# A change to a kernel

A Trainium2 kernel in raw Bass. Each change is traced through the code before it is run; then its result is given, and at the end why.

## The inputs

From the reference program:

~~~python
D_MODEL = 1024
BATCH = 1
SEQ = 256
DEPTH = 2
GRID_W = 64
CTX_LEN = 256
N_EVEN = (DEPTH + 1) // 2
N_ODD = DEPTH // 2
EPS = 1e-6
N_MOD = 6
GROUP_DIM = 64
HY_WIDTH = 3 * D_MODEL // 4
FN_WIDTH = D_MODEL - HY_WIDTH
FN_GROUPS = FN_WIDTH // GROUP_DIM
EVEN_IN = 3 * HY_WIDTH + FN_WIDTH
HY_EMB_DIM = 33
HY_FILTER_HIDDEN = 64
HY_DECAY_TARGET = 1e-2
HY_FAST_DECAY_PCT = 0.3
HY_SLOW_DECAY_PCT = 1.5
D_FF = ((8 * D_MODEL // 3 + 255) // 256) * 256
HEAD_DIM = 64
N_Q_HEADS = (D_MODEL // 2) // HEAD_DIM
N_KV_HEADS = 2
Q_PER_KV = N_Q_HEADS // N_KV_HEADS
ATT_WIDTH = N_Q_HEADS * HEAD_DIM
KV_WIDTH = N_KV_HEADS * HEAD_DIM
SC_WIDTH = D_MODEL - ATT_WIDTH
ODD_IN = ATT_WIDTH + 2 * KV_WIDTH + 3 * SC_WIDTH
WINDOW = 128
BLOCK = 128
ROPE_BASE = 10000.0
N_EXPERTS = 8
TOP_K = 2
D_FF_EXPERT = 7 * D_MODEL // 2
NEG_INF = -1e30
kernel_name = "hybrid_hyena_fnet_shortconv_swa_moe_dit"
~~~

The reference program's inputs, by name, type and shape:

~~~text
x: float32 [1, 256, 1024]
c: float32 [1, 1024]
ctx: float32 [1, 256, 1024]
c_ctx: float32 [1024]
e_ada_w: float32 [1, 1024, 6144]
e_ada_b: float32 [1, 6144]
e_norm1: float32 [1, 1024]
e_norm2: float32 [1, 1024]
e_w_in: float32 [1, 1024, 2560]
e_hy_short: float32 [1, 3, 2304]
e_hy_w1: float32 [1, 33, 64]
e_hy_b1: float32 [1, 64]
e_hy_freq: float32 [1, 64]
e_hy_w2: float32 [1, 64, 64]
e_hy_b2: float32 [1, 64]
e_hy_w3: float32 [1, 64, 1536]
e_hy_skip: float32 [1, 768]
e_w_out: float32 [1, 1024, 1024]
e_ffn_wg: float32 [1, 1024, 2816]
e_ffn_wu: float32 [1, 1024, 2816]
e_ffn_wd: float32 [1, 2816, 1024]
o_ada_w: float32 [1, 1024, 6144]
o_ada_b: float32 [1, 6144]
o_norm1: float32 [1, 1024]
o_norm2: float32 [1, 1024]
o_w_in: float32 [1, 1024, 2304]
o_q_norm: float32 [1, 64]
o_k_norm: float32 [1, 64]
o_sink: float32 [1, 8]
o_sc_conv: float32 [1, 3, 512]
o_w_out: float32 [1, 1024, 1024]
o_router_w: float32 [1, 1024, 8]
o_router_b: float32 [1, 8]
o_moe_wg: float32 [1, 8, 1024, 3584]
o_moe_wu: float32 [1, 8, 1024, 3584]
o_moe_wd: float32 [1, 8, 3584, 1024]
~~~

## The kernel

This version passes the check below. Parts that the changes do not touch are left out, as marked.

~~~python
from contextlib import ExitStack
import numpy as np
import concourse.bass as bass
from concourse import mybir
F32 = mybir.dt.float32
F32R = mybir.dt.float32r
I32 = mybir.dt.int32
ACT = mybir.ActivationFunctionType
ALU = mybir.AluOpType
AX = mybir.AxisListType
P = 128
D = 1024
KT = D // P
L = 256
T = 2 * L
EPS = 1e-6
HY = 768
HT = HY // P
HALF = HY // 2
FF_PAIRS = 2816 // 256
NEXP = 8
CHUNK = 512
NCH = 3584 // CHUNK
ROUND_BLOCKS = 6 * NCH
OVER = 3
NTAB = NEXP + OVER + 1
RAW = 6
SPLIT = 3
BLK = 2048
POOL_SLOT = 5
ADA_BLOCKS = 48
WIN, WOUT, FFN = 10, 4, 6 * FF_PAIRS
OWIN, OWOUT = 9, 4
J_WIN = 0
J_WOUT = J_WIN + WIN
J_FFN = J_WOUT + WOUT
J_OWIN = J_FFN + FFN
J_OWOUT = J_OWIN + OWIN
J_MOE = J_OWOUT + OWOUT
WIN_TILES = [18, 19] + [s + 2 * i + a for i in range(3) for s in (6, 12, 0) for a in range(2)]
OWIN_TILES = [4, 5, 0, 1, 2, 3] + [6 + s + i for i in range(4) for s in (4, 8, 0)]
VEC = {}
def _columns():
    at = 0
    for name, n in (("e_ada_b", 48), ("o_ada_b", 48), ("e_norm1", 8), ("e_norm2", 8), ("o_norm1", 8),
                    ("o_norm2", 8), ("short", 54), ("skip", 6), ("b1", 1), ("freq", 1), ("b2", 1),
                    ("q_norm", 1), ("k_norm", 1), ("sc", 12), ("sink", 8), ("router_b", 8), ("cond", 16)):
        VEC[name] = slice(at, at + n)
        at += n
    return at
NVEC = _columns()
HEADS = [h for i in range(4) for h in (i, i + 4)]
ROUND = 1.5 * 2 ** 23
TURN = (6.28125, float(2 * np.pi - 6.28125))
def gate_block(c):
    return 6 * c - 2 if c else 0
def down_block(c):
    return 6 * c + 8 if c < NCH - 1 else ROUND_BLOCKS - 2
class Steps:
    def __init__(self, engine, sem):
        self.engine, self.sem, self.n = engine, sem, 0
    def step(self, instruction):
        instruction.then_inc(self.sem, 1)
        self.n += 1
        self.engine.wait_ge(self.sem, self.n)
def block_at(j, turn=0, per=0):
    b = ADA_BLOCKS + j
    uses = b // RAW + 1
    return b % RAW, (uses + turn * (per // RAW) if per else uses)
def build(nc, a, out):
    ctx = ExitStack()
    with ctx:
        def sb(name, shape, dt=F32, where=ctx):
            return where.enter_context(nc.sbuf_tensor(name, shape, dt))
        def sem(name):
            return ctx.enter_context(nc.semaphore(name))
        raw = sb("raw", [P, RAW, BLK])
# ... lines 78 to 81 left out
        vec = sb("vec", [P, NVEC])
        ident = sb("ident", [P, P])
        mean = sb("mean", [P, P])
        emod = sb("emod", [P, 48, 2])
        omod = sb("omod", [P, 48, 2])
        gain = sb("gain", [P, 4, KT, 2])
        scond = sb("scond", [P, 16])
# ... lines 89 to 123 left out
        rstd = sb("rstd", [P, T], where=norm)
        ffn = ExitStack()
        facc = sb("facc", [P, KT, T], where=ffn)
        ahi = sb("ahi", [P, 2, T], F32R, where=ffn)
        alo = sb("alo", [P, 2, T], F32R, where=ffn)
        sil = sb("sil", [P, 2, T], where=ffn)
        ffn.close()
        odd = ExitStack()
        qt = sb("qt", [P, 4, L], where=odd)
        kpad = sb("kpad", [P, 2, T], where=odd)
        vpad = sb("vpad", [P, 4, 2, P], where=odd)
        ysc = sb("ysc", [P, 4, L], where=odd)
        mask = sb("mask", [P, 2, L], where=odd)
# ... lines 137 to 199 left out
        ps = [ctx.enter_context(nc.psum_tensor(f"ps{i}", [P, 512], F32)) for i in range(8)]
        raw_loaded = [sem(f"raw_loaded{i}") for i in range(RAW)]
        raw_free = [sem(f"raw_free{i}") for i in range(RAW)]
# ... lines 203 to 211 left out
        c_mask = sem("c_mask")
        c_moe = sem("c_moe")
        c_iota = sem("c_iota")
        setup = sem("setup")
        zeroed = sem("zeroed")
        silu_c = sem("silu_c")
        mods = sem("mods")
        f_ps = sem("f_ps")
        f_arg = sem("f_arg")
        f_sin = sem("f_sin")
        f_taps = sem("f_taps")
        f_abs = sem("f_abs")
        f_k = sem("f_k")
# ... lines 225 to 245 left out
        m_ready = sem("m_ready")
        x_ps = sem("x_ps")
        x_prod = sem("x_prod")
        x_spec = sem("x_spec")
        skips = sem("skips")
        o_ps = sem("o_ps")
        res_done = sem("res_done")
        ff_silu = sem("ff_silu")
        ff_a = sem("ff_a")
        ff_hi = sem("ff_hi")
        ff_lo = sem("ff_lo")
        ff_d = sem("ff_d")
        ff_added = sem("ff_added")
        q_ps = sem("q_ps")
# ... lines 260 to 306 left out
        def oin_free(n):
            if n < 6:
                return (v_copy, 1) if n == 1 else (q_raw, max(n, 1))
            return (s_gc, s_hx, s_y)[(n - 6) % 3], (n - 6) // 3 + 1
        def col(name, i=0, n=1):
            at = VEC[name].start + i
            return vec[:, at:at + n]
        def half(ap):
            return ap.rearrange("p (s t) -> p s t", s=2)
        def split_block(j):
            return whi[:, j % SPLIT, :], wlo[:, j % SPLIT, :]
        @block.sync
        def _(sp):
            def load(slot, uses, src, n=BLK):
                if not (isinstance(uses, int) and uses == 1):
                    sp.wait_ge(raw_free[slot], uses - 1)
                sp.dma_start(raw[:, slot, 0:n], src).then_inc(raw_loaded[slot], 16)
            def at(src, i):
                return src[bass.ds(i, 1)].rearrange("a p n -> p (a n)")
            for s in range(RAW):
                load(s, 1, a["w_ada"][s])
            with sp.Fori(1, ADA_BLOCKS // RAW) as r:
                for s in range(RAW):
                    load(s, r + 1, at(a["w_ada"], r * RAW + s))
            for j in range(WIN):
                load(*block_at(J_WIN + j), a["w_in"][j])
            for j in range(WOUT):
                load(*block_at(J_WOUT + j), a["w_out"][j])
            with sp.Fori(0, FF_PAIRS) as r:
                for s in range(6):
                    load(*block_at(J_FFN + s, r, 6), at(a["w_ffn"], r * 6 + s), BLK // 2)
            for j in range(OWIN):
                load(*block_at(J_OWIN + j), a["w_oin"][j])
            for j in range(OWOUT):
                load(*block_at(J_OWOUT + j), a["w_oout"][j])
            def round_of(r, expert):
                for i in range(ROUND_BLOCKS):
                    load(*block_at(J_MOE + i, r, ROUND_BLOCKS), at(a["w_moe"], expert * ROUND_BLOCKS + i))
            with sp.Fori(0, NEXP) as r:
                round_of(r, r)
            sp.wait_ge(r_tab, 1)
            crowded = sp.value_load(infoi[0:1, 0:1], min_val=0, max_val=OVER)
            with sp.Fori(NEXP, NEXP + OVER) as r:
                with sp.If(r < crowded + NEXP):
                    round_of(r, sp.value_load(infoi[0:1, bass.ds(r - (NEXP - 1), 1)], min_val=0, max_val=NEXP - 1))
            sp.wait_ge(y_done, KT)
            sp.dma_start(out.rearrange("(k p) t -> p k t", p=P), res[:, :, 0:L]).then_inc(stored, 16)
            sp.wait_ge(stored, 16)
        @block.tensor
        def _(pe):
            mm = nc.tensor.matmul
            def wait_block(j, turn=0, per=0):
                slot, uses = block_at(j, turn, per)
                pe.wait_ge(raw_free[slot], uses)
            def three(dst, w, x, start, stop):
                mm(dst, w[0], x[0], start=start, stop=False)
                mm(dst, w[0], x[1], start=False, stop=False)
                return mm(dst, w[1], x[0], start=False, stop=stop)
            def hidden(k, n):
                return hhi[:, k, 0:n], hlo[:, k, 0:n]
            def weights(j, at):
                return whi[:, j % SPLIT, at:at + P], wlo[:, j % SPLIT, at:at + P]
            def modulation(r0, r1, bank=7, first=0):
                with pe.Fori(r0, r1) as r:
                    for s in range(RAW):
                        pe.wait_ge(raw_loaded[s], (r + 1) * 16)
                        for q in range(2):
                            dst = ps[bank][:, bass.ds(r * 24 + ((s * 2 + q) * 2 - first * 24), 2)]
                            for k in range(KT):
                                m = mm(dst, raw[:, s, k * 256 + q * P:k * 256 + q * P + P],
                                       scond[:, 2 * k:2 * k + 2], start=(k == 0), stop=(k == KT - 1))
                        m.then_inc(raw_free[s], 1)
            def filter_taps(h):
                pe.wait_ge(f_sin, 2)
                if h:
                    pe.wait_ge(f_taps, 1)
                for t in range(2):
                    for side in range(2):
                        m = mm(ps[2 * side + t][:, 0:HALF], sred[:, t * P:(t + 1) * P],
                               w3[:, side * HY + h * HALF:side * HY + (h + 1) * HALF], start=True, stop=True)
                m.then_inc(f_ps, 1)
            def filter_spectrum(h):
                pe.wait_ge(f_taps, h + 1)
                tiles = ((dft, 0, hs), (dft2, P, hs), (dft, P, hs), (dft2, 0, hd), (dft, 3 * P, hd))
                for m_, (table, at, src) in enumerate(tiles):
                    n = 5 * h + m_
                    if n >= 2:
                        pe.wait_ge(f_kcopy, n - 1)
                    for k in range(2):
                        m = mm(ps[4 + n % 2][:, 0:HALF], table[:, k, at:at + P], src[:, k, :],
                               start=(k == 0), stop=(k == 1))
                    m.then_inc(f_k, 1)
                pe.wait_ge(f_abs, h + 1)
                for c in range(3):
                    for i, src in enumerate((hf, hf, hb, hb)):
                        m = mm(ps[6][:, 3 * h + c:3 * h + c + 1], src[:, i % 2, c * P:(c + 1) * P], ones[:],
                               start=(i == 0), stop=(i == 3))
                m.then_inc(f_l1, 1)
            pe.wait_ge(c_filt, 16 * 6)
            mm(ps[0][0:64, 0:L], w12[0:33, 0:64], zt[:], start=True, stop=True).then_inc(f_ps, 1)
            pe.wait_ge(silu_c, 1)
            modulation(0, 1)
            pe.wait_ge(f_sin, 1)
            mm(ps[1][0:64, 0:L], w12[0:64, 64:128], sred[:], start=True, stop=True).then_inc(f_ps, 1)
            modulation(1, 2)
            filter_taps(0)
            modulation(2, 3)
            pe.wait_ge(setup, 1)
            filter_spectrum(0)
            filter_taps(1)
            modulation(3, 4)
            filter_spectrum(1)
            def norm_mean(n, s, width):
                pe.wait_ge(n_sum, 7 * n + 7)
                if n == 0:
                    pe.wait_ge(f_il1, 1)
                mm(ps[6][:, 0:width], mean[:], s[:, 0:width], start=True, stop=True).then_inc(n_mean, 1)
            norm_mean(0, ssum0, T)
            modulation(4, 8, 3, 4)
            def transpose_u(c):
                pe.wait_ge(u_made, c + 1)
                if c >= 2:
                    pe.wait_ge(ut_copy, c - 1)
                for s in range(4):
                    m = nc.tensor.transpose(ps[4 + c % 2][:, s * P:(s + 1) * P], u[:, c, s * P:(s + 1) * P], ident[:])
                m.then_inc(ut_ps, 1)
            for n in range(2 * WIN):
                j, q = n // 2, n % 2
                if q == 0:
                    wait_block(J_WIN + j)
                if n >= 4:
                    pe.wait_ge(w_free, n - 3)
                if n == 3:
                    pe.wait_ge(mods, 1)
                for k in range(KT):
                    if n == 0:
                        pe.wait_ge(n_ready, k + 1)
                    m = three(ps[n % 4][:], weights(J_WIN + j, k * 256 + q * P), hidden(k, T), k == 0, k == KT - 1)
                m.then_inc(used if q else w_ps, 1)
                if n >= 9 and (n - 9) % 6 == 0:
# ... lines 447 to 469 left out
            def forward(i):
                if i >= 2:
                    pe.wait_ge(x_prod, i - 1)
                for part in range(4):
                    for k in range(2):
                        m = mm(half(ps[2 * (i % 2) + part // 2][:, (part % 2) * 256:(part % 2) * 256 + 256]),
                               dft[:, k, part * P:(part + 1) * P], tok[:, :, k, i * P:(i + 1) * P],
                               start=(k == 0), stop=(k == 1))
                m.then_inc(x_ps, 1)
            def backward(i):
# ... lines 480 to 484 left out
                else:
                    pe.wait_ge(m_ready, i + 1)
                for s in range(2):
                    for part in range(4):
# ... lines 489 to 497 left out
            def project_out(j0, order, width, ready):
                for n in range(KT):
# ... lines 500 to 504 left out
                    for i, k in enumerate(order):
                        if n == 0:
                            pe.wait_ge(m_ready, ready[1][i])
                        m = three(ps[n % 4][:, 0:width], weights(j0 + j, k * 256 + q * P), hidden(k, width),
                                  i == 0, i == KT - 1)
                    m.then_inc(used if q else o_ps, 1)
            project_out(J_WOUT, (6, 7, 0, 1, 2, 3, 4, 5), T, (0, range(1, 9)))
            norm_mean(1, ssum, T)
            def ffn_in(first, bank, free, turn, pair, per):
                for h in range(2):
                    j = first + h
                    wait_block(j, turn, per)
                    if h == 0 and free is not None:
                        pe.wait_ge(free, 2 * pair)
                    for q in range(2):
                        for kk in range(4):
                            k = 4 * h + kk
                            if free is None and bank == 0 and q == 0:
                                pe.wait_ge(n_ready, 8 + k + 1)
                            m = three(ps[bank + q][:], weights(j, kk * 256 + q * P), hidden(k, T),
                                      k == 0, k == KT - 1)
                    m.then_inc(used, 1)
            def ffn_down(first, turn, pair, per):
                wait_block(first, turn, per)
                wait_block(first + 1, turn, per)
                pe.wait_ge(ff_lo, 2 * pair + 2)
                for d in range(KT):
                    pe.wait_ge(ff_added, 8 * pair + d + 1)
                    m0 = three(ps[4 + d % 4][:], weights(first, d * P), (ahi[:, 0], alo[:, 0]), True, False)
                    m = three(ps[4 + d % 4][:], weights(first + 1, d * P), (ahi[:, 1], alo[:, 1]), False, True)
                    if d == KT - 1:
                        m0.then_inc(used, 1)
                    m.then_inc(used if d == KT - 1 else ff_d, 1)
            ffn_in(J_FFN, 0, None, 0, 0, 0)
            ffn_in(J_FFN + 2, 2, None, 0, 0, 0)
            with pe.Fori(0, FF_PAIRS - 1) as r:
                ffn_in(J_FFN + 4, 0, ff_silu, r, r + 1, 6)
                ffn_down(J_FFN + 6, r, r, 6)
                ffn_in(J_FFN + 8, 2, ff_a, r, r + 1, 6)
            ffn_down(J_FFN + FFN - 2, 0, FF_PAIRS - 1, 0)
            norm_mean(2, ssum, T)
            def qk_square(y):
                pe.wait_ge(q_sq, 1 if y == 0 else 1 + 2 * y)
                if y == 0:
                    pe.wait_ge(c_odd, 48)
                if y == 1:
                    pe.wait_ge(v_done, 1)
                if y == 2:
                    pe.wait_ge(q_root, 1)
                mm(ps[4 + y % 2][:], bd64[:], qsq[:, y], start=True, stop=True).then_inc(q_ms, 1)
            def qk_rotate(y):
                pe.wait_ge(q_n, y + 1)
                if y == 2:
                    pe.wait_ge(q_done, 1)
                mm(ps[6 + y % 2][:], rot[:], qn[:, y], start=True, stop=True).then_inc(q_rot, 1)
            def transpose_v():
                pe.wait_ge(v_copy, 1)
                for s in range(4):
                    m = nc.tensor.transpose(ps[5][:, s * P:(s + 1) * P], vt[:, s * P:(s + 1) * P], ident[:])
                m.then_inc(v_ps, 1)
# ... lines 565 to 591 left out
            for b in range(2):
                for x in range(8):
# ... lines 594 to 600 left out
                    mm(ps[x % 4][:], qt[:, head % 4, b * P:(b + 1) * P], kpad[:, head // 4, :],
                       start=True, stop=True).then_inc(a_s, 1)
                for x in range(9):
                    g = 8 * b + x
# ... lines 605 to 643 left out
            mm(ps[7][:, 16:24], tri[:, 1], sel[:, 0], start=True, stop=False)
            mm(ps[7][:, 16:24], tri[:, 1], sel[:, 1], start=False, stop=True).then_inc(r_pos, 1)
            def gather(h, made):
                pe.wait_ge(hot_made, made)
                for kk in range(4):
                    k = 4 * h + kk
                    for i in range(4):
                        src = hklo if i % 2 else hkhi
                        m = mm(ps[7][:, kk * P:(kk + 1) * P], src[:, i // 2, k * P:(k + 1) * P], hot[:, i // 2],
                               start=(i == 0), stop=(i == 3))
                m.then_inc(misc, 1)
            def scatter(q):
                for kk in range(2):
                    k = 2 * q + kk
                    mm(ps[7][:, kk * L:(kk + 1) * L], yhi[:, k * P:(k + 1) * P], hott[:], start=True, stop=False)
                    m = mm(ps[7][:, kk * L:(kk + 1) * L], ylo[:, k * P:(k + 1) * P], hott[:], start=False, stop=True)
                m.then_inc(misc, 1)
# ... lines 661 to 664 left out
            def round_of(r):
                def block_wait(i):
                    wait_block(J_MOE + i, r, ROUND_BLOCKS)
                    return J_MOE + i
                def rhs(j, at):
                    return whi[:, j % SPLIT, at:at + CHUNK], wlo[:, j % SPLIT, at:at + CHUNK]
                def chunk_in(c, first, bank):
                    for h in range(2):
                        j = block_wait(first + h)
                        for kk in range(4):
                            k = 4 * h + kk
                            w = rhs(j, kk * CHUNK)
                            mm(ps[bank][:], ghi[:, k], w[0], start=(k == 0), stop=False)
                            mm(ps[bank][:], ghi[:, k], w[1], start=False, stop=False)
                            m = mm(ps[bank][:], glo[:, k], w[0], start=False, stop=(k == KT - 1))
                        m.then_inc(used, 1)
                def gate(c):
                    if c == 0:
                        pe.wait_ge(misc_free, 7 * r + 2)
                    pe.wait_ge(e_a, NCH * r + (max(c - 1, 0) + 1))
                    chunk_in(c, gate_block(c), c % 2)
                def up(c):
                    chunk_in(c, gate_block(c) + 2, 2 + c % 2)
                def turn(c):
                    pe.wait_ge(e_a, NCH * r + (c + 2))
                    pe.wait_ge(e_lo, NCH * r + (c + 1))
                    for i in range(4):
                        m = nc.tensor.transpose(ps[6][:, i * P:(i + 1) * P], am[:, i * P:(i + 1) * P], ident[:])
                    m.then_inc(e_t, 1)
# ... lines 694 to 706 left out
                def spare(i):
                    pe.wait_ge(misc_free, 2 + 7 * r + i)
# ... lines 709 to 746 left out
        def _(act):
            def copy(dst, src, scale=1.0):
                return nc.scalar.activation(dst, src, ACT.Copy, scale=scale)
            def split(j, turn=0, per=0, n=BLK):
                slot, uses = block_at(j, turn, per)
                act.wait_ge(raw_loaded[slot], uses * 16)
                if per or j >= SPLIT:
                    act.wait_ge(used, turn * per + (j - SPLIT + 1) if per else j - SPLIT + 1)
                copy(whi[:, j % SPLIT, 0:n], raw[:, slot, 0:n]).then_inc(hi_made, 1)
            done = [0]
            def until(j_end):
                while done[0] < j_end:
                    j = done[0]
                    split(j, n=BLK // 2 if J_FFN <= j < J_OWIN else BLK)
                    done[0] += 1
# ... lines 762 to 806 left out
                def copy_u(c):
                    act.wait_ge(ut_ps, c + 1)
                    copy(utok[:, :, c * P:(c + 1) * P],
                         ps[4 + c % 2][:].rearrange("p (s c) -> p s c", s=4)).then_inc(ut_copy, 1)
# ... lines 811 to 833 left out
            def silu(turn):
                for q in range(2):
                    act.wait_ge(ff_lo, turn)
                    nc.scalar.activation(sil[:, q], ps[q][:], ACT.Silu).then_inc(ff_silu, 1)
            def split_a(turn):
                for q in range(2):
                    act.wait_ge(ff_a, turn + q + 1)
                    copy(ahi[:, q], sil[:, q]).then_inc(ff_hi, 1)
# ... lines 842 to 857 left out
            def qk_root(y):
                act.wait_ge(q_ms, y + 1)
                act.wait_ge(q_n, y) if y else None
                nc.scalar.activation(rr[:], ps[4 + y % 2][:], ACT.Sqrt, bias=eps[:]).then_inc(q_root, 1)
            for n in range(2 * OWIN):
                until(min(J_OWIN + n // 2 + 3, J_MOE))
# ... lines 864 to 871 left out
                elif n < 6:
                    y, at = n // 2, (n % 2) * L
                    nc.scalar.activation(qsq[:, y, at:at + L], src[:, 0:L], ACT.Square).then_inc(q_sq, 1)
                    copy(qraw[:, y, at:at + L], src[:, 0:L]).then_inc(q_raw, 1)
                elif (n - 6) % 3 == 0:
                    if n > 6:
# ... lines 878 to 916 left out
            def split_gathered(h, count, gathered):
                act.wait_ge(misc, count)
                copy(ghi[:, 4 * h:4 * h + 4, :], ps[7][:].rearrange("p (k c) -> p k c", k=4)).then_inc(g_hi, 1)
            split_gathered(0, 1, 0)
            split_gathered(1, 2, 0)
            def result_hi():
                for n in range(2):
                    nc.scalar.activation(yhi[:, n * CHUNK:(n + 1) * CHUNK], ps[4 + n][:], ACT.Identity,
                                         scale=wslot[:]).then_inc(e_yhi, 1)
# ... lines 926 to 929 left out
                def chunk_hi(c):
                    act.wait_ge(e_t, NCH * r + c + 1)
                    copy(athi[:], ps[6][:].rearrange("p (k c) -> p k c", k=4)).then_inc(e_hi, 1)
# ... lines 933 to 962 left out
        def _(dve):
            vv = nc.vector
            own = Steps(dve, dve_s)
            def split(j, turn=0, per=0, n=BLK):
                slot, uses = block_at(j, turn, per)
                if slot == POOL_SLOT:
                    return
                dve.wait_ge(hi_made, turn * per + (j + 1) if per else j + 1)
                vv.tensor_tensor(wlo[:, j % SPLIT, 0:n], raw[:, slot, 0:n], whi[:, j % SPLIT, 0:n].bitcast(F32),
                                 ALU.subtract).then_inc(raw_free[slot], 1)
            done = [0]
            def until(j_end):
                while done[0] < j_end:
                    j = done[0]
                    split(j, n=BLK // 2 if J_FFN <= j < J_OWIN else BLK)
                    done[0] += 1
# ... lines 979 to 999 left out
                own.step(m)
                own.step(vv.memset(hb[0:1, 0, :], 0.0))
                vv.tensor_tensor(hs[:], hf[:], hb[:], ALU.add)
                vv.tensor_tensor(hd[:], hf[:], hb[:], ALU.subtract).then_inc(f_taps, 1)
            dve.wait_ge(f_l1, 2)
            vv.reciprocal(il1[:], ps[6][:, 0:HT]).then_inc(f_il1, 1)
            def modulations(mod, bank, bias, norms, g, done=None):
                dst = mod[:]
                own.step(vv.tensor_tensor(dst, ps[bank][:, 0:96].rearrange("p (t c) -> p t c", c=2),
                                          col(bias, 0, 48).unsqueeze(2).to_broadcast([P, 48, 2]), ALU.add))
                for i in range(2):
                    m = vv.scalar_tensor_tensor(out=gain[:, g + i], in0=mod[:, 8 + 24 * i:16 + 24 * i, :], scalar=1.0,
                                                in1=col(norms[i], 0, 8).unsqueeze(2).to_broadcast([P, 8, 2]),
                                                op0=ALU.add, op1=ALU.mult)
                if done is None:
                    own.step(m)
                else:
                    m.then_inc(done, 1)
            def norm_dve(n, src, sqb, rs, width, mod, shift, full=None):
                dve.wait_ge(n_root, n + 1)
                own.step(vv.reciprocal(rs[:, 0:width], rs[:, 0:width]))
                def lo(d):
                    dve.wait_ge(n_hi, 8 * n + d + 1)
                    h = sqb[:, d % 2, 0:width] if full is None else full[:, d, :]
                    vv.tensor_tensor(hlo[:, d, 0:width], h, hhi[:, d, 0:width].bitcast(F32),
                                     ALU.subtract).then_inc(n_ready, 1)
                for d in range(KT):
                    h = sqb[:, d % 2, 0:width] if full is None else full[:, d, :]
                    if d >= 2:
                        dve.wait_ge(n_ready, 8 * n + d - 1)
                    own.step(vv.tensor_tensor(h, src[:, d, 0:width], rs[:, 0:width], ALU.mult))
                    for s in range(width // L):
                        m = vv.tensor_scalar(h[:, s * L:(s + 1) * L], h[:, s * L:(s + 1) * L], gain[:, n, d, s:s + 1],
                                             mod[:, shift + d, s:s + 1], ALU.mult, ALU.add)
                    m.then_inc(n_h, 1)
                    if d:
                        lo(d - 1)
                lo(KT - 1)
            dve.wait_ge(raw_free[RAW - 1], 4)
            modulations(emod, 7, "e_ada_b", ("e_norm1", "e_norm2"), 0)
            norm_dve(0, xin, sq0, rstd0, T, emod, 0)
            dve.wait_ge(raw_free[RAW - 1], 8)
            modulations(omod, 3, "o_ada_b", ("o_norm1", "o_norm2"), 2, mods)
            dve.wait_ge(mods, 1)
            for n, tile in enumerate(WIN_TILES):
                until(J_WIN + n // 2 + 3)
                if n < 2:
                    continue
                i, kind, q = (n - 2) // 6, (n - 2) % 6 // 2, n % 2
                dst = half((tmp[:, q], tmp[:, 2 + q], x0c[:, 2 * i + q])[kind])
# ... lines 1050 to 1053 left out
                vv.scalar_tensor_tensor(out=dst[:, :, 0:L - 1], in0=src[:, :, 1:L], scalar=col("short", 36 + tile),
                                        in1=dst[:, :, 0:L - 1], op0=ALU.mult, op1=ALU.add).then_inc(w_free, 1)
                if kind == 1:
                    dve.wait_ge(w_free, n + 1)
                    vv.tensor_tensor(u[:, 2 * i + q], tmp[:, q], tmp[:, 2 + q], ALU.mult).then_inc(u_made, 1)
            for q in range(2):
                dve.wait_ge(m_hi, q + 1)
                vv.tensor_tensor(hlo[:, HT + q], ps[4 + q][:], hhi[:, HT + q].bitcast(F32),
                                 ALU.subtract).then_inc(m_ready, 1)
            def products(i):
                dve.wait_ge(x_ps, i + 1)
                dve.wait_ge(m_ps, i + 2)
                at = slice(i * P, (i + 1) * P)
                re, im = ps[2 * (i % 2)], ps[2 * (i % 2) + 1]
                pairs = ((re, kf[:, 0:3:2, at]), (im, kf[:, 3:5, at]), (re, kf[:, 3:5, at]), (im, kf[:, 1:3, at]))
                for n, (x, k) in enumerate(pairs):
                    m = vv.tensor_tensor(tmp[:, n].rearrange("p (m s c) -> p m s c", m=2, s=2),
                                         x[:].rearrange("p (m s c) -> p m s c", m=2, s=2),
                                         k.unsqueeze(2).to_broadcast([P, 2, 2, P]), ALU.mult)
                m.then_inc(x_prod, 1)
            def result(i):
                dve.wait_ge(m_ps, i + 3)
                dve.wait_ge(skips, i + 1)
                own.step(vv.scalar_tensor_tensor(out=u[:, i], in0=ps[4 + i % 2][:], scalar=il1[:, i:i + 1],
                                                 in1=u[:, i], op0=ALU.mult, op1=ALU.add))
                vv.tensor_tensor(x0c[:, i], u[:, i], x0c[:, i], ALU.mult).then_inc(m_z, 1)
            def result_lo(i):
                dve.wait_ge(m_hi, 3 + i)
                vv.tensor_tensor(hlo[:, i], x0c[:, i], hhi[:, i].bitcast(F32), ALU.subtract).then_inc(m_ready, 1)
            products(0)
            for i in range(HT):
# ... lines 1085 to 1089 left out
            result_lo(HT - 1)
            def residual(n, j, base, mod, width, lookahead):
                until(lookahead)
                dve.wait_ge(*((used, j + 1) if n % 2 else (o_ps, base // 2 + n // 2 + 1)))
                for s in range(width // L):
                    m = vv.scalar_tensor_tensor(out=res[:, n, s * L:(s + 1) * L], in0=ps[n % 4][:, s * L:(s + 1) * L],
                                                scalar=mod[:, 16 + n, s:s + 1], in1=res[:, n, s * L:(s + 1) * L],
                                                op0=ALU.mult, op1=ALU.add)
                m.then_inc(res_done, 1)
# ... lines 1099 to 1103 left out
            def add_down(turn, last):
                for d in range(KT):
                    if d < KT - 1:
                        dve.wait_ge(ff_d, turn * 7 + d + 1)
                    else:
                        dve.wait_ge(used, last)
                    dve.wait_ge(ff_added, turn * 8 + (d + 1))
                    vv.tensor_tensor(facc[:, d], facc[:, d], ps[4 + d % 4][:], ALU.add).then_inc(ff_added, 1)
            def activate(turn, last):
                dve.wait_ge(used, last)
                for q in range(2):
                    dve.wait_ge(ff_silu, turn * 2 + (q + 1))
                    vv.tensor_tensor(sil[:, q], sil[:, q], ps[2 + q][:], ALU.mult).then_inc(ff_a, 1)
                for q in range(2):
                    dve.wait_ge(ff_hi, turn * 2 + (q + 1))
                    vv.tensor_tensor(alo[:, q], sil[:, q], ahi[:, q].bitcast(F32), ALU.subtract).then_inc(ff_lo, 1)
            until(J_FFN + 6)
            activate(0, J_FFN + 4)
            with dve.Fori(0, FF_PAIRS - 1) as r:
                for x in range(2, 5):
                    split(J_FFN + 4 + x, r, 6, BLK // 2)
                add_down(r, r * 6 + (J_FFN + 8))
                for x in range(5, 8):
                    split(J_FFN + 4 + x, r, 6, BLK // 2)
                activate(r + 1, r * 6 + (J_FFN + 10))
            done[0] = J_FFN + FFN
            add_down(FF_PAIRS - 1, J_FFN + FFN)
            for d in range(KT):
                dve.wait_ge(ff_added, 4 + 8 * FF_PAIRS) if d == 0 else None
                for s in range(2):
                    m = vv.scalar_tensor_tensor(out=res[:, d, s * L:(s + 1) * L], in0=facc[:, d, s * L:(s + 1) * L],
                                                scalar=emod[:, 40 + d, s:s + 1], in1=res[:, d, s * L:(s + 1) * L],
                                                op0=ALU.mult, op1=ALU.add)
                m.then_inc(res_done, 1)
            until(J_OWIN + 1)
            norm_dve(2, res, sq, rstd, T, omod, 0)
            def qk_norm(y):
                dve.wait_ge(q_root, y + 1)
                own.step(vv.reciprocal(rr[:], rr[:]))
                dve.wait_ge(q_raw, 1 + 2 * y)
                vv.scalar_tensor_tensor(out=qn[:, y], in0=qraw[:, y], scalar=col("q_norm" if y else "k_norm"),
                                        in1=rr[:], op0=ALU.mult, op1=ALU.mult).then_inc(q_n, 1)
# ... lines 1146 to 1165 left out
            def pad_v():
                dve.wait_ge(v_ps, 1)
                dve.wait_ge(zeroed, 2)
                v = ps[5][:].rearrange("p (s c) -> p s c", s=4)
                vv.tensor_copy(vpad[:, :, 0, 0:64], v[:, :, 0:64])
                vv.tensor_copy(vpad[:, :, 1, 64:128], v[:, :, 64:128]).then_inc(v_done, 1)
# ... lines 1172 to 1200 left out
            dve.wait_ge(m_hi, 9)
            vv.tensor_tensor(hlo[:, 4:8, 0:L], ysc[:], hhi[:, 4:8, 0:L].bitcast(F32), ALU.subtract).then_inc(m_ready, 1)
            dve.wait_ge(c_mask, 16)
            for b in range(2):
# ... lines 1205 to 1221 left out
                vv.tensor_tensor(hlo[:, 0:4, b * P:(b + 1) * P], ps[6 + b][:].rearrange("p (k c) -> p k c", k=4),
                                 hhi[:, 0:4, b * P:(b + 1) * P].bitcast(F32), ALU.subtract).then_inc(m_ready, 1)
            for n in range(KT):
                residual(n, J_OWOUT + n // 2, 8, omod, L, min(J_OWOUT + n // 2 + 3, J_MOE))
            norm_dve(3, res, sq, rstd, L, omod, 24, full=ht)
            def by_expert(x):
                return x.unsqueeze(2).to_broadcast([P, 2, NEXP, NEXP])
            def by_token(x):
                return x.unsqueeze(2).to_broadcast([P, 2, NEXP])
# ... lines 1231 to 1277 left out
            def one_hot(turn):
                vv.tensor_copy(cw[:].unsqueeze(2), ctab[:, :, bass.ds(turn, 1)])
                for t in range(2):
                    m = vv.tensor_scalar(hot[:, t], iota[:], ptab[:, t, bass.ds(turn, 1)], None, ALU.is_equal)
                m.then_inc(hot_made, 1)
# ... lines 1283 to 1289 left out
            def gathered_lo(h, count):
                dve.wait_ge(g_hi, count)
                k = slice(4 * h, 4 * h + 4)
                vv.tensor_tensor(glo[:, k, :], ps[7][:].rearrange("p (k c) -> p k c", k=4), ghi[:, k, :].bitcast(F32),
                                 ALU.subtract).then_inc(misc_free, 1)
# ... lines 1295 to 1297 left out
            def result_lo_part(count):
                for n in range(2):
                    dve.wait_ge(e_yhi, count - 1 + n)
                    m = vv.scalar_tensor_tensor(out=ylo[:, n * CHUNK:(n + 1) * CHUNK], in0=ps[4 + n][:], scalar=wslot[:],
                                                in1=yhi[:, n * CHUNK:(n + 1) * CHUNK].bitcast(F32),
                                                op0=ALU.mult, op1=ALU.subtract)
                m.then_inc(e_y, 1)
            def add_scattered(q, count):
                dve.wait_ge(misc, count)
                vv.tensor_tensor(macc[:, 2 * q:2 * q + 2, :], macc[:, 2 * q:2 * q + 2, :], half(ps[7][:]),
                                 ALU.add).then_inc(misc_free, 1)
            def round_of(r):
                def chunk_lo(c):
                    dve.wait_ge(e_hi, NCH * r + c + 1)
                    vv.tensor_tensor(atlo[:], ps[6][:].rearrange("p (k c) -> p k c", k=4), athi[:].bitcast(F32),
                                     ALU.subtract).then_inc(e_lo, 1)
# ... lines 1314 to 1348 left out
        def _(pool):
            gp = nc.gpsimd
            def split(j, turn=0, per=0, n=BLK):
                slot, uses = block_at(j, turn, per)
                if slot != POOL_SLOT:
                    return
                pool.wait_ge(hi_made, turn * per + (j + 1) if per else j + 1)
                gp.tensor_tensor(wlo[:, j % SPLIT, 0:n], raw[:, slot, 0:n], whi[:, j % SPLIT, 0:n].bitcast(F32),
                                 ALU.subtract).then_inc(raw_free[slot], 1)
            done = [0]
            def until(j_end):
                while done[0] < j_end:
                    j = done[0]
                    split(j, n=BLK // 2 if J_FFN <= j < J_OWIN else BLK)
                    done[0] += 1
            def sums(n, sqb, s, width):
                for d in range(1, KT):
                    pool.wait_ge(n_sq, 8 * n + d + 1)
                    if d > 1:
                        pool.wait_ge(n_sum, 7 * n + d - 1)
                    first = sqb[:, 0, 0:width] if d == 1 else s[:, 0:width]
                    gp.tensor_tensor(s[:, 0:width], first, sqb[:, d % 2, 0:width], ALU.add).then_inc(n_sum, 1)
            gp.memset(ones[:], 1.0).then_inc(setup, 1)
            gp.memset(eps[:], EPS).then_inc(setup, 1)
# ... lines 1373 to 1384 left out
            until(J_WOUT + 3)
            pool.wait_ge(m_ready, 8)
            pool.dma_start(res[:], a["xt"].rearrange("(k p) t -> p k t", p=P)).then_inc(c_res, 16)
            until(J_FFN)
            sums(1, sq, ssum, T)
            pool.wait_ge(m_ready, 8)
            for i in range(4):
                gp.memset(facc[:, 2 * i:2 * i + 2], 0.0).then_inc(ff_added, 1)
            until(J_FFN + 6)
            with pool.Fori(0, FF_PAIRS - 1) as r:
# ... lines 1395 to 1402 left out
            for src, dst in ((a["c_rope"], rope[:]), (a["c_sq"][2], rot[:]), (a["c_sq"][3], bd64[:])):
                pool.dma_start(dst, src).then_inc(c_odd, 16)
            pool.dma_start(mask[:], a["c_mask"]).then_inc(c_mask, 16)
            until(J_MOE)
            sums(3, sq, ssum, L)
            pool.wait_ge(m_ready, 11)
            for src, dst in ((a["c_rw"], rw[:]), (a["c_low"], low[:]), (a["c_enum"], enum[:])):
                pool.dma_start(dst, src).then_inc(c_moe, 16)
            pool.dma_start(tri[:], a["c_tri"]).then_inc(c_moe, 16)
            pool.dma_start(iota[:], a["c_iota"]).then_inc(c_iota, 16)
# ... lines 1413 to 1416 left out
            def round_of(r):
                for x in range(ROUND_BLOCKS):
                    split(J_MOE + x, r, ROUND_BLOCKS)
# ... lines 1420 to 1426 left out
def tables():
# ... lines 1428 to 1458 left out
    turn = place * freq[:, None]
# ... lines 1460 to 1479 left out
    }
def column_tiles(w):
    n = w.shape[1] // 256
    return w.reshape(KT, P, n, 256).transpose(2, 1, 0, 3).reshape(n, P, BLK)
def by_tiles(w, order, axis):
    tiles = np.split(w, w.shape[axis] // P, axis)
    return np.concatenate([tiles[i] for i in order], axis)
def vectors(x):
    v = np.zeros((P, NVEC), np.float32)
    def put(name, a):
        v[:a.shape[0], VEC[name]] = a
    def cols(a):
        return a.reshape(-1, P).T
# ... lines 1493 to 1506 left out
def layout(x):
    a = {k: np.ascontiguousarray(v, dtype=np.float32) for k, v in tables().items()}
    a["c_vec"] = vectors(x)
    a["xt"] = np.concatenate([x["x"][0].T, x["ctx"][0].T], 1)
    a["c_w12"] = np.zeros((64, P), np.float32)
    a["c_w12"][0:33, 0:64] = x["e_hy_w1"][0]
    a["c_w12"][:, 64:] = x["e_hy_w2"][0]
    a["c_w3"] = x["e_hy_w3"][0]
    a["w_ada"] = np.concatenate([column_tiles(x["e_ada_w"][0]), column_tiles(x["o_ada_w"][0])])
    a["w_in"] = column_tiles(by_tiles(x["e_w_in"][0], WIN_TILES, 1))
    a["w_out"] = column_tiles(x["e_w_out"][0])
    gate, up = (x[n][0].reshape(2, 4, P, FF_PAIRS, 256).transpose(3, 0, 2, 1, 4).reshape(FF_PAIRS, 2, P, 1024)
                for n in ("e_ffn_wg", "e_ffn_wu"))
    down = x["e_ffn_wd"][0].reshape(FF_PAIRS, 2, P, D)
    order = [gate[0], up[0]]
# ... lines 1522 to 1544 left out
def kernel(**inputs):
    import concourse.bacc as bacc
    from concourse.bass_utils import run_bass_kernel_spmd
    arrays = {n: np.ascontiguousarray(v) for n, v in layout({n: np.asarray(v) for n, v in inputs.items()}).items()}
    nc = bacc.Bacc("TRN2", target_bir_lowering=False, num_devices=1)
    a = {n: nc.dram_tensor(n, v.shape, F32, kind="ExternalInput").ap() for n, v in arrays.items()}
    out = nc.dram_tensor("out", (D, L), F32, kind="ExternalOutput").ap()
    build(nc, a, out)
    r = run_bass_kernel_spmd(nc, [arrays], core_ids=[0])
    return np.ascontiguousarray(r.results[0]["out"].T)[None]
~~~

## The check

Each version is built for the chip and then run in the instruction-level simulator with its race detector on. The run must end, and the outputs must be finite and agree with the reference within bounds. A version can fail by a data race, a semaphore race, a deadlock, NaN or inf, wrong values, a read of memory that it has not written, or a refusal by the build. The simulator fills memory that was never written with NaN and refuses most reads of bytes that still belong to an earlier tile.

## Change 1, to the kernel above

~~~diff
--- before.py
+++ after.py
@@ -28,7 +28,7 @@
 SPLIT = 3
 BLK = 2048
 POOL_SLOT = 5
-ADA_BLOCKS = 48
+ADA_BLOCKS = 24
 WIN, WOUT, FFN = 10, 4, 6 * FF_PAIRS
 OWIN, OWOUT = 9, 4
 J_WIN = 0
@@ -127,6 +127,7 @@
         ahi = sb("ahi", [P, 2, T], F32R, where=ffn)
         alo = sb("alo", [P, 2, T], F32R, where=ffn)
         sil = sb("sil", [P, 2, T], where=ffn)
+        oada = sb("oada", [P, 2, BLK], where=ffn)
         ffn.close()
         odd = ExitStack()
         qt = sb("qt", [P, 4, L], where=odd)
@@ -215,7 +216,6 @@
         setup = sem("setup")
         zeroed = sem("zeroed")
         silu_c = sem("silu_c")
-        mods = sem("mods")
         f_ps = sem("f_ps")
         f_arg = sem("f_arg")
         f_sin = sem("f_sin")
@@ -250,6 +250,9 @@
         skips = sem("skips")
         o_ps = sem("o_ps")
         res_done = sem("res_done")
+        oa_loaded = [sem(f"oa_loaded{i}") for i in range(2)]
+        oa_used = sem("oa_used")
+        oa_read = sem("oa_read")
         ff_silu = sem("ff_silu")
         ff_a = sem("ff_a")
         ff_hi = sem("ff_hi")
@@ -332,9 +335,22 @@
                 load(*block_at(J_WIN + j), a["w_in"][j])
             for j in range(WOUT):
                 load(*block_at(J_WOUT + j), a["w_out"][j])
-            with sp.Fori(0, FF_PAIRS) as r:
-                for s in range(6):
+            def load_oada(first, turn, again):
+                for s in range(2):
+                    if again:
+                        sp.wait_ge(oa_used, 2 * turn + s + 1)
+                    sp.dma_start(oada[:, s], first(s)).then_inc(oa_loaded[s], 16)
+            for s in range(4):
+                load(*block_at(J_FFN + s), a["w_ffn"][s], BLK // 2)
+            sp.wait_ge(m_ready, KT)
+            load_oada(lambda s: a["w_oada"][s], 0, False)
+            with sp.Fori(0, FF_PAIRS - 1) as r:
+                for s in range(4, 10):
                     load(*block_at(J_FFN + s, r, 6), at(a["w_ffn"], r * 6 + s), BLK // 2)
+                load_oada(lambda s: at(a["w_oada"], r * 2 + (2 + s)), r, True)
+            for s in range(FFN - 2, FFN):
+                load(*block_at(J_FFN + s), a["w_ffn"][s], BLK // 2)
+            load_oada(lambda s: a["w_oada"][2 * FF_PAIRS + s], FF_PAIRS - 1, True)
             for j in range(OWIN):
                 load(*block_at(J_OWIN + j), a["w_oin"][j])
             for j in range(OWOUT):
@@ -366,16 +382,15 @@
                 return hhi[:, k, 0:n], hlo[:, k, 0:n]
             def weights(j, at):
                 return whi[:, j % SPLIT, at:at + P], wlo[:, j % SPLIT, at:at + P]
-            def modulation(r0, r1, bank=7, first=0):
-                with pe.Fori(r0, r1) as r:
-                    for s in range(RAW):
-                        pe.wait_ge(raw_loaded[s], (r + 1) * 16)
-                        for q in range(2):
-                            dst = ps[bank][:, bass.ds(r * 24 + ((s * 2 + q) * 2 - first * 24), 2)]
-                            for k in range(KT):
-                                m = mm(dst, raw[:, s, k * 256 + q * P:k * 256 + q * P + P],
-                                       scond[:, 2 * k:2 * k + 2], start=(k == 0), stop=(k == KT - 1))
-                        m.then_inc(raw_free[s], 1)
+            def modulation(r):
+                for s in range(RAW):
+                    pe.wait_ge(raw_loaded[s], (r + 1) * 16)
+                    for q in range(2):
+                        n = 2 * (r * RAW + s) + q
+                        for k in range(KT):
+                            m = mm(ps[7][:, 2 * n:2 * n + 2], raw[:, s, k * 256 + q * P:k * 256 + q * P + P],
+                                   scond[:, 2 * k:2 * k + 2], start=(k == 0), stop=(k == KT - 1))
+                    m.then_inc(raw_free[s], 1)
             def filter_taps(h):
                 pe.wait_ge(f_sin, 2)
                 if h:
@@ -405,16 +420,16 @@
             pe.wait_ge(c_filt, 16 * 6)
             mm(ps[0][0:64, 0:L], w12[0:33, 0:64], zt[:], start=True, stop=True).then_inc(f_ps, 1)
             pe.wait_ge(silu_c, 1)
-            modulation(0, 1)
+            modulation(0)
             pe.wait_ge(f_sin, 1)
             mm(ps[1][0:64, 0:L], w12[0:64, 64:128], sred[:], start=True, stop=True).then_inc(f_ps, 1)
-            modulation(1, 2)
+            modulation(1)
             filter_taps(0)
-            modulation(2, 3)
+            modulation(2)
             pe.wait_ge(setup, 1)
             filter_spectrum(0)
             filter_taps(1)
-            modulation(3, 4)
+            modulation(3)
             filter_spectrum(1)
             def norm_mean(n, s, width):
                 pe.wait_ge(n_sum, 7 * n + 7)
@@ -422,7 +437,6 @@
                     pe.wait_ge(f_il1, 1)
                 mm(ps[6][:, 0:width], mean[:], s[:, 0:width], start=True, stop=True).then_inc(n_mean, 1)
             norm_mean(0, ssum0, T)
-            modulation(4, 8, 3, 4)
             def transpose_u(c):
                 pe.wait_ge(u_made, c + 1)
                 if c >= 2:
@@ -436,8 +450,6 @@
                     wait_block(J_WIN + j)
                 if n >= 4:
                     pe.wait_ge(w_free, n - 3)
-                if n == 3:
-                    pe.wait_ge(mods, 1)
                 for k in range(KT):
                     if n == 0:
                         pe.wait_ge(n_ready, k + 1)
@@ -529,19 +541,32 @@
                 wait_block(first + 1, turn, per)
                 pe.wait_ge(ff_lo, 2 * pair + 2)
                 for d in range(KT):
-                    pe.wait_ge(ff_added, 8 * pair + d + 1)
-                    m0 = three(ps[4 + d % 4][:], weights(first, d * P), (ahi[:, 0], alo[:, 0]), True, False)
-                    m = three(ps[4 + d % 4][:], weights(first + 1, d * P), (ahi[:, 1], alo[:, 1]), False, True)
+                    pe.wait_ge(ff_added, 8 * pair + (d + 2 if d >= 3 else 4))
+                    m0 = three(ps[4 + d % 3][:], weights(first, d * P), (ahi[:, 0], alo[:, 0]), True, False)
+                    m = three(ps[4 + d % 3][:], weights(first + 1, d * P), (ahi[:, 1], alo[:, 1]), False, True)
                     if d == KT - 1:
                         m0.then_inc(used, 1)
                     m.then_inc(used if d == KT - 1 else ff_d, 1)
+            def odd_modulation(unit):
+                pe.wait_ge(oa_read, unit + 1)
+                for s in range(2):
+                    pe.wait_ge(oa_loaded[s], unit * 16 + 16)
+                    for q in range(2):
+                        n = 2 * s + q
+                        for k in range(KT):
+                            m = mm(ps[7][:, 2 * n:2 * n + 2], oada[:, s, k * 256 + q * P:k * 256 + q * P + P],
+                                   scond[:, 2 * k:2 * k + 2], start=(k == 0), stop=(k == KT - 1))
+                    m.then_inc(oa_used, 1)
             ffn_in(J_FFN, 0, None, 0, 0, 0)
             ffn_in(J_FFN + 2, 2, None, 0, 0, 0)
+            odd_modulation(0)
             with pe.Fori(0, FF_PAIRS - 1) as r:
                 ffn_in(J_FFN + 4, 0, ff_silu, r, r + 1, 6)
                 ffn_down(J_FFN + 6, r, r, 6)
                 ffn_in(J_FFN + 8, 2, ff_a, r, r + 1, 6)
+                odd_modulation(r + 1)
             ffn_down(J_FFN + FFN - 2, 0, FF_PAIRS - 1, 0)
+            odd_modulation(FF_PAIRS)
             norm_mean(2, ssum, T)
             def qk_square(y):
                 pe.wait_ge(q_sq, 1 if y == 0 else 1 + 2 * y)
@@ -1003,18 +1028,12 @@
                 vv.tensor_tensor(hd[:], hf[:], hb[:], ALU.subtract).then_inc(f_taps, 1)
             dve.wait_ge(f_l1, 2)
             vv.reciprocal(il1[:], ps[6][:, 0:HT]).then_inc(f_il1, 1)
-            def modulations(mod, bank, bias, norms, g, done=None):
-                dst = mod[:]
-                own.step(vv.tensor_tensor(dst, ps[bank][:, 0:96].rearrange("p (t c) -> p t c", c=2),
-                                          col(bias, 0, 48).unsqueeze(2).to_broadcast([P, 48, 2]), ALU.add))
+            def gains(mod, norms, g):
                 for i in range(2):
                     m = vv.scalar_tensor_tensor(out=gain[:, g + i], in0=mod[:, 8 + 24 * i:16 + 24 * i, :], scalar=1.0,
                                                 in1=col(norms[i], 0, 8).unsqueeze(2).to_broadcast([P, 8, 2]),
                                                 op0=ALU.add, op1=ALU.mult)
-                if done is None:
-                    own.step(m)
-                else:
-                    m.then_inc(done, 1)
+                own.step(m)
             def norm_dve(n, src, sqb, rs, width, mod, shift, full=None):
                 dve.wait_ge(n_root, n + 1)
                 own.step(vv.reciprocal(rs[:, 0:width], rs[:, 0:width]))
@@ -1036,11 +1055,11 @@
                         lo(d - 1)
                 lo(KT - 1)
             dve.wait_ge(raw_free[RAW - 1], 4)
-            modulations(emod, 7, "e_ada_b", ("e_norm1", "e_norm2"), 0)
+            vv.tensor_tensor(emod[:], ps[7][:, 0:96].rearrange("p (t c) -> p t c", c=2),
+                             col("e_ada_b", 0, 48).unsqueeze(2).to_broadcast([P, 48, 2]), ALU.add).then_inc(oa_read, 1)
+            dve.wait_ge(oa_read, 1)
+            gains(emod, ("e_norm1", "e_norm2"), 0)
             norm_dve(0, xin, sq0, rstd0, T, emod, 0)
-            dve.wait_ge(raw_free[RAW - 1], 8)
-            modulations(omod, 3, "o_ada_b", ("o_norm1", "o_norm2"), 2, mods)
-            dve.wait_ge(mods, 1)
             for n, tile in enumerate(WIN_TILES):
                 until(J_WIN + n // 2 + 3)
                 if n < 2:
@@ -1108,7 +1127,7 @@
                     else:
                         dve.wait_ge(used, last)
                     dve.wait_ge(ff_added, turn * 8 + (d + 1))
-                    vv.tensor_tensor(facc[:, d], facc[:, d], ps[4 + d % 4][:], ALU.add).then_inc(ff_added, 1)
+                    vv.tensor_tensor(facc[:, d], facc[:, d], ps[4 + d % 3][:], ALU.add).then_inc(ff_added, 1)
             def activate(turn, last):
                 dve.wait_ge(used, last)
                 for q in range(2):
@@ -1117,8 +1136,14 @@
                 for q in range(2):
                     dve.wait_ge(ff_hi, turn * 2 + (q + 1))
                     vv.tensor_tensor(alo[:, q], sil[:, q], ahi[:, q].bitcast(F32), ALU.subtract).then_inc(ff_lo, 1)
+            def odd_modulation(unit):
+                dve.wait_ge(oa_used, unit * 2 + 2)
+                bias = vec[:, bass.ds(unit * 4 + VEC["o_ada_b"].start, 4)]
+                vv.tensor_tensor(omod[:, bass.ds(unit * 4, 4), :], ps[7][:, 0:8].rearrange("p (t c) -> p t c", c=2),
+                                 bias.unsqueeze(2).to_broadcast([P, 4, 2]), ALU.add).then_inc(oa_read, 1)
             until(J_FFN + 6)
             activate(0, J_FFN + 4)
+            odd_modulation(0)
             with dve.Fori(0, FF_PAIRS - 1) as r:
                 for x in range(2, 5):
                     split(J_FFN + 4 + x, r, 6, BLK // 2)
@@ -1126,8 +1151,12 @@
                 for x in range(5, 8):
                     split(J_FFN + 4 + x, r, 6, BLK // 2)
                 activate(r + 1, r * 6 + (J_FFN + 10))
+                odd_modulation(r + 1)
             done[0] = J_FFN + FFN
             add_down(FF_PAIRS - 1, J_FFN + FFN)
+            odd_modulation(FF_PAIRS)
+            dve.wait_ge(oa_read, FF_PAIRS + 2)
+            gains(omod, ("o_norm1", "o_norm2"), 2)
             for d in range(KT):
                 dve.wait_ge(ff_added, 4 + 8 * FF_PAIRS) if d == 0 else None
                 for s in range(2):
@@ -1512,7 +1541,8 @@
     a["c_w12"][0:33, 0:64] = x["e_hy_w1"][0]
     a["c_w12"][:, 64:] = x["e_hy_w2"][0]
     a["c_w3"] = x["e_hy_w3"][0]
-    a["w_ada"] = np.concatenate([column_tiles(x["e_ada_w"][0]), column_tiles(x["o_ada_w"][0])])
+    a["w_ada"] = column_tiles(x["e_ada_w"][0])
+    a["w_oada"] = column_tiles(x["o_ada_w"][0])
     a["w_in"] = column_tiles(by_tiles(x["e_w_in"][0], WIN_TILES, 1))
     a["w_out"] = column_tiles(x["e_w_out"][0])
     gate, up = (x[n][0].reshape(2, 4, P, FF_PAIRS, 256).transpose(3, 0, 2, 1, 4).reshape(FF_PAIRS, 2, P, 1024)
~~~

### Trace

1. The diff, in order.
 - `ADA_BLOCKS` goes from 48 to 24: slot and use numbers of every later block.
 - `oada` [P, 2, 2048] F32, 16 KiB per partition, is added at the end of stack `ffn`.
 - `mods` goes; `oa_loaded[0..1]`, `oa_used` and `oa_read` are new.
 - SP: the FFN loads become 4 + a loop of 6 + 2, with `load_oada` between them.
 - PE: `modulation(r)` is static, all in bank 7; `modulation(4, 8, 3, 4)` and the n == 3 wait on `mods` go.
 - PE: `ffn_down` uses banks 4 to 6, with new `ff_added` waits; `odd_modulation` uses bank 7.
 - DVE: `gains` replaces `modulations`; the wait on `raw_free[RAW - 1]` at 8 goes; `add_down` uses `d % 3`; `odd_modulation` writes `omod`.
 - Host: `w_ada` has 24 blocks, and `w_oada` is new.

2. `ADA_BLOCKS`. 24 % 6 = 0, so block j keeps its slot and only its use count drops by 4. SP loads use 1, then `Fori(1, 4)` loads uses 2 to 4. PE waits `(r + 1) * 16` for r = 0..3 and increments `raw_free[s]` four times. Block j = 0 is slot 0, use 5: its load waits for `raw_free` 4 and the split for 80. The loaders, splitters and PE all derive these from `block_at`, so the counts agree.

3. `modulation(r)`. n = 2*(6r + s) + q runs from 0 to 47, in columns 0:96 of bank 7. Old columns were r*24 + (2s + q)*2, the same numbers. DVE reads after `dve.wait_ge(raw_free[RAW - 1], 4)`. Could Pool, which also increments slot 5, meet that count? Its first split there needs use 5 loaded, which waits for those four PE increments. Closed.

4. Removed waits. The n == 3 wait guarded bank 3, which the odd modulation used to fill. Who else leaves data there? `filter_taps` writes banks 0 to 3, and `filter_spectrum(1)` waits for `f_taps` 2 and `f_abs` 2 on the same PE queue before any projection. DVE's wait at 8 guarded only that odd read. `emod` is written with an `oa_read` increment and `dve.wait_ge(oa_read, 1)` precedes `gains`, which ends in `own.step(m)`. The order that `own.step` gave remains.

5. SP block coverage. `FF_PAIRS` = 11 and FFN = 66. The first loop loads 0..3; `Fori(0, 10)` with s = 4..9 loads r*6 + s, which is 4..9 at r = 0, 34..39 at r = 5 and 58..63 at r = 9; the tail loads 64 and 65. The static tail's use count equals the turned one, since a turn adds 6 // 6 = 1. `w_oada`: unit 0 takes blocks 0, 1; loop trip r takes 2r + 2 + s, up to 20, 21; the tail takes 22, 23. All 24 are covered by units 0 to 11.

6. The oada handshake. Unit u, half s, is PE increment 2u + s + 1 of `oa_used`. SP's load of unit r + 1 into half s waits for `2 * turn + s + 1` with turn = r, which is the read of unit r. At the tail turn = 10 waits for 21 and 22, the reads of unit 10. PE waits `unit * 16 + 16`, with one DMA in flight per `oa_loaded[s]`, so a full count means landed data, as the Trainium skill's DMA page says of the full increment. Units on PE and DVE are 0, r + 1 = 1..10, and 11.

7. Bank 7 in the FFN. PE waits `oa_read` ≥ unit + 1: 1 (the `emod` read) for unit 0, 6 for unit 5, 12 for unit 11. DVE waits `unit * 2 + 2`. Thus writer and reader alternate. Each of the four column pairs completes its eight matmuls before the next starts. By the Trainium skill's PSUM page a starting matmul clears bits, not data, so finished columns survive. `ffn_down` no longer touches bank 7.

8. Three down banks. Pool's four memsets give `ff_added` 4; add d of pair p gives 4 + 8p + d + 1. Writing d ≥ 3 needs add d - 3, which is 8p + d + 2: exactly the new wait. For d < 3 the previous pair must be wholly added: 8p + 4. At p = 0, d = 0 that is the memsets alone, since no add can precede; at p = 10, d = 7 it is 89, add 4 of that pair. Banks are 4,5,6,4,5,6,4,5 in both `ffn_down` and `add_down`. `norm_mean(2)` uses bank 6 after `n_sum` 21, which follows the residual and so all adds.

9. Does SP block itself? Blocks 14..17 need slots freed by j = 8..11, and Pool's `until(J_WOUT + 3)` covers 11. `sp.wait_ge(m_ready, KT)` depends on the hyena work and w_in, none of it on an FFN block. At r = 0, SP loads 18..23, then waits `oa_used` 1; PE reaches unit 0 after blocks 14..17. DVE's `odd_modulation(0)` stands after `activate(0, ...)`, whose inputs are those same blocks.

10. Later trips. In DVE trip r = 0 the splits reach j = 25, needing SP's trip 1, which needs `oa_used` 2 from unit 0. PE then does 18..23 and unit 1 with `oa_loaded` 32 (SP trip 0) and `oa_read` 2 (DVE unit 0). At r = 9 DVE needs FFN blocks 64, 65; SP first waits for `oa_used` 20, unit 9, made by PE at the end of trip 8. The final unit load waits for unit 10, which precedes the last `ffn_down`; the w_oin loads follow it. No circle is formed.

11. `oada` against its neighbours in space. `ffn` was 16 + 4 + 4 + 4 = 28 KiB and becomes 44; the total cannot be formed, as allocations are left out. Could an earlier tenant still be in use at the first DMA? SP waits for `m_ready` 8, the last hyena result, the same point at which Pool starts clearing `facc`; earlier hyena, filter and norm readers precede that result. The full tenant list is left out.

12. Could a later tenant land too early? `kpad` (4..8 KiB) already overlays `facc`, whose last reader is DVE's residual. That residual now stands after DVE's wait for `oa_used` 24, so anything ordered after it is also ordered after the last `oada` read. The Pool waits ahead of the rope, `rot` and `bd64` DMAs are left out (1395 to 1402), so that they follow the residual is not printed; `mask`, at 16 KiB over `ahi`, comes after them on the queue.

13. Operands and values. `omod[:, bass.ds(unit * 4, 4), :]` ends at 48; the bias slice moves by 4 in the `o_ada_b` columns. DVE reads one PSUM tensor and one SBUF tensor, both F32, which is legal. `dve.wait_ge(oa_read, FF_PAIRS + 2)` = 13 = 1 + 12, so all of `omod` has landed before `gains(omod, ...)`, and `norm_dve(2, ...)` follows. `w_oada` is declared with every entry of `arrays`. `scond`, `vec` and `omod` are in the outer stack.

14. Weighing. All printed counts agree and no cycle or unordered bank access was found. The riskiest new access is the `oada` DMA over a reused region; `sp.wait_ge(m_ready, KT)` closes its start, and DVE's unit 11 wait before the residual closes its end for whatever follows the residual. The unseen allocation and Pool waits leave some doubt. The forecast is a pass.

Verdict before the run: it passes the check (chance of passing: 83 in 100).

### Result

The version passed the check.

## Why change 1 passed

A near version deadlocked:

~~~text
DeadlockException: Deadlock detected!
simulate(): machine quiescent with 8 timeline(s) still parked — deadlock:
  Core 0: PE waits for DVE, DVE waits for PE.
  The program has branches, so an instruction said to be still to come may never run.
  Core 0: PE is stuck at I-2516 (EventSemaphore, just before kernel.py:557): oa_read (Sem164) is 0 and must be >= 1. DVE I-7038 (TensorTensor, kernel.py:1141) would add 1, but DVE is stuck at it; 2 more instructions would add to it.
[cut]
~~~

From that version to this one:

~~~diff
--- before.py
+++ after.py
@@ -1056,6 +1056,7 @@
                 lo(KT - 1)
             dve.wait_ge(raw_free[RAW - 1], 4)
-            own.step(vv.tensor_tensor(emod[:], ps[7][:, 0:96].rearrange("p (t c) -> p t c", c=2),
-                                      col("e_ada_b", 0, 48).unsqueeze(2).to_broadcast([P, 48, 2]), ALU.add))
+            vv.tensor_tensor(emod[:], ps[7][:, 0:96].rearrange("p (t c) -> p t c", c=2),
+                             col("e_ada_b", 0, 48).unsqueeze(2).to_broadcast([P, 48, 2]), ALU.add).then_inc(oa_read, 1)
+            dve.wait_ge(oa_read, 1)
             gains(emod, ("e_norm1", "e_norm2"), 0)
             norm_dve(0, xin, sq0, rstd0, T, emod, 0)
~~~

The weak point is the start of the bank 7 handshake. PE's `odd_modulation` begins with `pe.wait_ge(oa_read, unit + 1)`, so unit 0 needs 1 before it writes `ps[7]`. DVE's unit 0 adds to `oa_read` only after `dve.wait_ge(oa_used, unit * 2 + 2)`, that is, after PE has done unit 0. The first count must therefore come from outside that pair. The `emod` read of `ps[7][:, 0:96]` supplies it with `.then_inc(oa_read, 1)`. That also orders the last reader of the even modulation before the new writes.

The near version ended that read in `own.step(...)`, which signals DVE's own semaphore. Its message shows PE stuck with `oa_read` "is 0 and must be >= 1", while DVE is stuck at I-7038, which would add that 1. It is a two-engine circle on every schedule. By the printed counts, `dve.wait_ge(oa_read, FF_PAIRS + 2)` would also have lacked one: 12 increments against 13 (not run, since the deadlock came first).

With the seed, unit u waits for u + 1: the `emod` read plus u DVE reads. The last wait, 13, is 1 + 12. The rule comes from the code's own counts, and the message confirms the first of them. A chip run of the near version is not run.

The trace in hindsight. Step 7 decided it: it gives PE's first `oa_read` count to the `emod` read, whose `oa_read` increment the near version lacked. Step 13 adds 13 = 1 + 12. The slot, block, `oa_used` and `ff_added` counts in steps 2, 5, 6, 8 and 10 recount correctly.

Step 11 is false in "the same point at which Pool starts clearing `facc`": both engines wait for `m_ready` 8, but Pool first runs `sums(1, sq, ssum, T)`, so SP's DMA may start earlier than the memsets.

Steps 11 and 12 rested on left-out allocations and Pool waits. The pass shows that the allocation fits and that the simulator reported no race over the reused region in that run; it does not print which lines order it.

To carry over. When one semaphore hands a PSUM bank back and forth between a writer that waits first and a reader that waits for the writer, find the increment from outside the pair that meets the first wait, then recount the final wait with that increment included.
